# A change to a kernel

A Trainium2 kernel in Tile. Each change is traced through the code before it is run; then its result is given, and at the end why.

## The inputs

From the reference program:

~~~python
D_MODEL = 1024
BATCH = 1
SEQ = 1024
DEPTH = 1
HG_HEADS = 4
HG_DK = 128
HG_DV = 128
HG_CHUNK = 64
HG_QK_WIDTH = HG_HEADS * HG_DK
HG_V_WIDTH = HG_HEADS * HG_DV
ATT_Q_HEADS = 8
ATT_KV_HEADS = 2
ATT_GROUP = ATT_Q_HEADS // ATT_KV_HEADS
ATT_HEAD_DIM = 64
ATT_Q_WIDTH = ATT_Q_HEADS * ATT_HEAD_DIM
ATT_KV_WIDTH = ATT_KV_HEADS * ATT_HEAD_DIM
WINDOW = 128
ATT_BLOCK = 128
PROJ_SIZES = (HG_QK_WIDTH, HG_QK_WIDTH, HG_V_WIDTH, HG_V_WIDTH,
              ATT_Q_WIDTH, ATT_KV_WIDTH, ATT_KV_WIDTH, D_MODEL, D_MODEL)
PROJ_WIDTH = sum(PROJ_SIZES)
N_GROUPS = 4
EXPERTS_PER_GROUP = 8
N_EXPERTS = N_GROUPS * EXPERTS_PER_GROUP
TOP_K_IN_GROUP = 2
D_EXPERT = 512
MOE_BLOCK = 256
DN_ALPHA = (2.0 * DEPTH) ** 0.25
DN_BETA = (8.0 * DEPTH) ** -0.25
LN_EPS = 1e-5
RMS_EPS = 1e-6
NEG_INF = -1e30
kernel_name = "hybrid_hgrn2_swa_hiermoe_deepnorm"
_drawn_inputs = setup_inputs
def setup_inputs(seed: int = 0) -> dict:
    key = jax.random.key(seed)
    ks = jax.random.split(key, 20)
    n = jax.random.normal
    f32 = jnp.float32
    L = DEPTH
    return {
        "x": n(ks[0], (BATCH, SEQ, D_MODEL), f32),
        "lb_logits": 0.1 * n(ks[1], (DEPTH + 1, HG_QK_WIDTH), f32),
        "w_in": n(ks[2], (L, D_MODEL, PROJ_WIDTH), f32) * D_MODEL ** -0.5,
        "hg_norm_w": 1.0 + 0.02 * n(ks[3], (L, HG_DV), f32),
        "sinks": 0.5 * n(ks[4], (L, ATT_Q_HEADS), f32),
        "w_branch_a": n(ks[5], (L, HG_V_WIDTH, D_MODEL), f32) * HG_V_WIDTH ** -0.5,
        "w_branch_b": n(ks[6], (L, ATT_Q_WIDTH, D_MODEL), f32) * ATT_Q_WIDTH ** -0.5,
        "w_out": n(ks[7], (L, D_MODEL, D_MODEL), f32) * (D_MODEL ** -0.5 * DN_BETA),
        "ln1_g": 1.0 + 0.02 * n(ks[8], (L, D_MODEL), f32),
        "ln1_b": 0.02 * n(ks[9], (L, D_MODEL), f32),
        "router_group_w": n(ks[10], (L, D_MODEL, N_GROUPS), f32) * D_MODEL ** -0.5,
        "router_group_b": 0.01 * n(ks[11], (L, N_GROUPS), f32),
        "router_expert_w": n(ks[12], (L, D_MODEL, N_EXPERTS), f32) * D_MODEL ** -0.5,
        "router_expert_b": 0.01 * n(ks[13], (L, N_EXPERTS), f32),
        "w_exp_gate": n(ks[14], (L, N_EXPERTS, D_MODEL, D_EXPERT), f32) * D_MODEL ** -0.5,
        "w_exp_up": n(ks[15], (L, N_EXPERTS, D_MODEL, D_EXPERT), f32) * D_MODEL ** -0.5,
        "w_exp_down": n(ks[16], (L, N_EXPERTS, D_EXPERT, D_MODEL), f32) * (D_EXPERT ** -0.5 * DN_BETA),
        "ln2_g": 1.0 + 0.02 * n(ks[17], (L, D_MODEL), f32),
        "ln2_b": 0.02 * n(ks[18], (L, D_MODEL), f32),
    }
def setup_inputs(seed=0):
    import zlib
    import numpy as np
    out = dict(_drawn_inputs(seed))
    spreads = {}
    factors = {'lb_logits': 7.395,
     'hg_norm_w': 22.478,
     'sinks': 19.7,
     'router_group_b': 25.445,
     'router_expert_b': 5.706,
     'ln2_g': 8.265,
     'ln2_b': 8.349}
    for name, (base, spread) in spreads.items():
        noise = np.random.default_rng([zlib.crc32(name.encode()), seed]).standard_normal(out[name].shape)
        drawn = base * np.exp(spread * noise) if base else spread * noise
        out[name] = __import__('jax').numpy.asarray(drawn.astype(out[name].dtype))
    for name, factor in factors.items():
        out[name] = (out[name] * factor).astype(out[name].dtype)
    return out
~~~

## The kernel

This version passes the check below. Parts that the changes do not touch are left out, as marked.

~~~python
import numpy as np
import concourse.bass as bass
import concourse.tile as tile
from concourse import mybir
F32 = mybir.dt.float32
F32R = mybir.dt.float32r
I32 = mybir.dt.int32
AF = mybir.ActivationFunctionType
ALU = mybir.AluOpType
AX = mybir.AxisListType
PSUM = bass.MemoryType.PSUM
DRAM = bass.MemoryType.DRAM
T = 1024
D = 1024
NE = 32
# ... lines 16 to 20 left out
LAST = (7, 15, 23, 31)
ORDER = tuple(e for e in range(NE) if e not in LAST) + LAST
RUNS = [slice(b, b + 32) for b in range(0, 128, 32)]
LEVELS = (64, 32, 16, 8, 4, 2, 1)
def constants():
# ... lines 26 to 33 left out
    parts["slot"] = np.tile(np.arange(128)[None, :], (128, 1))
# ... lines 35 to 42 left out
    where, at, arrays = {}, 0, []
    for k, a in parts.items():
# ... lines 45 to 47 left out
        arrays.append(a)
# ... lines 49 to 51 left out
class Builder:
    S2 = {"ob", "as", "aph", "apl", "ach", "acl", "oT", "hq", "hk", "hl", "hv", "hg", "hkd", "hkT", "hqb", "hst", "hE", "hS", "hsq", "ho",
          "rxT", "rlT", "hh", "hth", "htl"}
    NQ = 18
    NX = 9
    NRAW = 14
    LA = 3
# ... lines 59 to 61 left out
    def tile(self, shape, dt, tag, bufs, name=None):
# ... lines 63 to 69 left out
    def q8(self, shape, dt=F32, name="q8"):
        return self.tile(shape, dt, "q8", self.NQ, name)
    def q4(self, shape, pair, dt=F32):
        if pair in self.pairs:
            t = self.pairs.pop(pair)[:, 1024:2048]
# ... lines 75 to 119 left out
    def setup(self):
        nc, a = self.nc, self.a
        nc.scalar.preload_act_table_set("natural_log_exp_and_others")
        self.const = self.tile([128, NCORE], F32, "base", 1, "const")
        self.mhalf = self.tile([128, 8], F32, "base", 1, "mhalf")
# ... lines 125 to 127 left out
        self.zd = dr.tile([T, D], F32, name="zd")
# ... lines 129 to 151 left out
    def split_x(self, half, raws):
        self.xh.append([])
        self.xl.append([])
        for raw in raws:
            h, l = self.halved(raw)
            self.xh[half].append(h)
            self.xl[half].append(l)
# ... lines 159 to 198 left out
    def weave(main, filler, total, start=0.0):
        fed, t = 0.0, 0.0
        for i, fn in enumerate(main):
# ... lines 202 to 204 left out
            fn()
        while t is not None:
            t = next(filler, None)
    def att_proj(self):
# ... lines 209 to 212 left out
        x0.append(self.load_x(0, 1))
        raw.append(self.wload_half(2048, 1))
# ... lines 215 to 226 left out
        def first():
            w, xs = [], self.split_x(0, x0)
            gens = [self.proj_T(w, ct, 0) for ct in range(2)]
            for j in range(4):
                next(xs)
                if j % 2 == 0:
                    w.append(self.wsplit_half(raw[j // 2]))
# ... lines 234 to 239 left out
        w = first()
# ... lines 241 to 252 left out
        for half in range(2):
# ... lines 254 to 259 left out
            vts.append(vt)
# ... lines 261 to 266 left out
    def attention(self):
        nc = self.nc
        lo, hi = slice(0, 64), slice(64, 128)
        V = {}
# ... lines 271 to 321 left out
        def turn(n, g):
            s = V.pop(("s", n, g))
# ... lines 324 to 336 left out
        def values(n, g):
            o_ps = self.bank("pa", (128, 4, 128))
            todo = [(b, p) for b, parts in V.pop(("p", n, g)) for p in parts]
            for j in range(2):
                for k, (b, p) in enumerate(todo):
                    nc.tensor.matmul(o_ps[:, 2 * j:2 * j + 2], self.av[:, b, j], p[:, 2 * j:2 * j + 2],
                                     start=k == 0, stop=k == len(todo) - 1)
# ... lines 344 to 349 left out
            if g:
                self.store_T(V.pop(("o", n)), self.obd, n)
# ... lines 352 to 358 left out
        return [fn for _, fn in sorted(groups, key=lambda t: t[0])]
# ... lines 360 to 383 left out
        self.nw = self.tile([128, 128], F32, "base", 1, "nw")
        nc.sync.dma_start(self.nw, a["norm_w"].partition_broadcast(128))
    def stream(self):
# ... lines 387 to 389 left out
        raws = [self.wload(cols.pop(0)), self.wload(cols.pop(0))]
        w = self.wsplit(raws.pop(0))
        for p in plan:
# ... lines 393 to 397 left out
            w = self.wsplit(raws.pop(0)) if raws else None
            if cols:
                raws.append(self.wload(cols.pop(0)))
# ... lines 401 to 455 left out
    def hgrn(self):
        nc = self.nc
        mm = nc.tensor.matmul
        V = {}
# ... lines 460 to 469 left out
        def load(n):
            t0 = slice(n * 128, n * 128 + 128)
            for nm, src in (("hl", self.hl[:, :, t0]), ("hk", self.hk[:, :, t0]), ("hq", self.hq[:, :, t0]),
                            ("hv", self.hv[t0].rearrange("p (h k) -> p h k", h=4)),
                            ("hg", self.hg[t0].rearrange("p (h k) -> p h k", h=4))):
                V[nm, n] = self.tile([128, 4, 128], F32, nm, 2)
                nc.sync.dma_start(V[nm, n], src)
# ... lines 477 to 503 left out
        def level(n, h, pp, shift):
            e, st = V.pop(("e", n, h)), V["st", n]
# ... lines 506 to 513 left out
            def post():
# ... lines 515 to 521 left out
            return post
# ... lines 523 to 527 left out
        def levels(n, hs):
# ... lines 529 to 531 left out
            for post in posts:
                post()
# ... lines 534 to 553 left out
        def state(n):
            kd, v, ebl = V.pop(("kd", n)), V["hv", n], V["d", n][2]
# ... lines 556 to 566 left out
        def output(n):
            st, v, qb, gt = V.pop(("st", n)), V["hv", n], V["d", n][1], V["hg", n]
# ... lines 569 to 582 left out
        def out(n):
            self.out_T(V.pop(("o", n)).rearrange("p h d -> p (h d)"), self.oad, n, "pb")
        none = lambda: None
        groups = []
        for n in range(8):
            at = 4 * n
            groups += [(at, lambda n=n: (prep_diag(n), prep_levels(n, (1, 2))), lambda n=n: levels(n, (1, 2))),
                       (at + 1, lambda n=n: prep_levels(n, (4, 8)), lambda n=n: levels(n, (4, 8))),
                       (at + 2, lambda n=n: (n < 7 and load(n + 1), prep_levels(n, (16, 32))), lambda n=n: levels(n, (16, 32))),
# ... lines 592 to 595 left out
        load(0)
# ... lines 597 to 608 left out
    def mixing_loads(self):
# ... lines 610 to 623 left out
        def load_gates(half, jt):
            self.gates[jt] = []
            for b in range(2):
                g = self.st2()
                nc.sync.dma_start(g, self.gated[8 * b + jt, :, half * 512:half * 512 + 512])
                self.gates[jt].append(g)
        return load_wab, load_o, load_gates
    def at(self, b, fn, first=False):
        d = self.stages.setdefault(b, [])
        d.insert(0 if first else len(d), fn)
    def halves(self, dst, key, raw, eng=None):
        dst[key] = self.halved(raw, eng)
    def mixing_start(self):
        load_wab, load_o, load_gates = self.loads = self.mixing_loads()
        def first():
            for j in range(4):
                load_o(-2, 0, "ba"[j // 2], j % 2)
        def second():
            for fn in self.stages.pop(-2):
                fn()
# ... lines 644 to 646 left out
        def third():
            for fn in self.stages.pop(-2):
                fn()
            load_wab(2, 1)
        return first, second, third
    def mixing(self):
# ... lines 653 to 668 left out
        wo, xr, mg, u, before = {}, {}, {}, {}, {}
        wab, ot, gates, stages, halves = self.wab, self.ot, self.gates, self.stages, self.halves
        load_wab, load_o, load_gates = self.loads
        def at(d, b, fn):
            d.setdefault(b, []).append(fn)
# ... lines 674 to 681 left out
        def branch(half, jt):
            pss = []
            h, l = wab.pop(jt)
            for b, nm in enumerate("ab"):
# ... lines 686 to 689 left out
                pss.append(ps)
# ... lines 691 to 694 left out
            def post():
                ga, gb = gates.pop(jt)
# ... lines 697 to 701 left out
            return post
        def project(b, i, c):
# ... lines 704 to 713 left out
            def post():
# ... lines 715 to 721 left out
            return post
        def norm(b, i, t, mv):
            for c in range(2):
                self.scale(t, mv, g1, b1, c)
            self.at(b + 2 * (i < 7), lambda: store(i, t))
# ... lines 727 to 729 left out
            for n, d in enumerate(batch[1]):
                fn = self.batch[n]
                if n < 2:
                    self.at(b + d, lambda fn=fn: fn(i, t))
                elif i == batch[0][-1]:
                    self.late_stages.setdefault(b + d, []).append(fn)
        def store(i, t):
            for d in (self.x1d, self.zd):
                nc.sync.dma_start(d[i * 128:i * 128 + 128, :], t)
        main = []
        for half in range(2):
            b0 = 16 * half
            for jt in range(8):
                main.append(lambda b, half=half, jt=jt: branch(half, jt))
# ... lines 744 to 747 left out
            for i in range(4 * half, 4 * half + 4):
                bi = b0 + 8 + 2 * (i % 4)
                for c in range(2):
                    main.append(lambda b, i=i, c=c: project(b, i, c))
# ... lines 752 to 757 left out
        for b in range(24, 31):
            if b != 27:
                at(before, b, lambda b: self.fetch())
        at(before, 6, lambda b: constants())
        tick, gen = 0, None
        while tick < 2 * len(main) or stages or self.late_stages:
            post = None
            if tick < 2 * len(main):
                if tick % 2 == 0:
                    for fn in before.pop(tick // 2, []):
                        fn(tick // 2)
                    gen = main[tick // 2](tick // 2)
                    next(gen)
                else:
                    post = self.run(gen)
            due = stages.get(tick, [])
            while due:
                due.pop(0)()
            stages.pop(tick, None)
            if post:
                post()
            for fn in self.late_stages.pop(tick, []):
                fn()
            self.warm(self.WARM.get(tick, 0))
            tick += 1
            if tick >= 2 * len(main) - 1:
                for _ in range(2 if tick < 2 * len(main) + 1 else 1):
                    self.fetch(True)
# ... lines 786 to 799 left out
    def small(self, n, nm, bufs=1):
        return self.tile([128] + (list(n) if isinstance(n, tuple) else [n]), F32, "r" + nm, bufs)
    BATCHES = ((0, 1), (4, 5, 6, 10, 14)), ((2, 3), (4, 5, 6, 10, 14)), ((4, 5), (2, 3, 4, 6, 7)), ((6, 7), (1, 2, 2, 3, 4))
    def router(self, batch):
        nc, vec, t = self.nc, self.nc.vector, self.small
        V = {}
# ... lines 806 to 808 left out
        def turn(i, x1):
            V["xT", i] = []
            for j in range(2):
# ... lines 812 to 816 left out
                V["xT", i].append(xT)
        def logits(i, _):
            lg = self.pa[0:36, 0:128]
            for j, xT in enumerate(V.pop(("xT", i))):
# ... lines 821 to 831 left out
        def choose():
# ... lines 833 to 847 left out
            for j in range(2):
                ms.append(first_max(em, 32, "ab"[j], eid[:, :, j:j + 1]))
# ... lines 850 to 857 left out
            sums = [self.asum]
            for k in range(n):
                new = t(32, "sum", 6)
                if sums[-1] is None:
                    vec.tensor_copy(new, asg[:, k])
                else:
                    vec.tensor_add(new, sums[-1], asg[:, k])
                sums.append(new)
            self.asum = sums[-1]
            vec.tensor_reduce(gs, ge, axis=AX.X, op=ALU.add)
            V["r"] = asg, oh, sums, gs, d
        def place():
            asg, oh, sums, gs, d = V["r"]
            b0 = batch[0]
            rk = self.pa[:, 288:288 + 32 * n].rearrange("p (n c) -> p n c", n=n)
            for k in range(n):
                nc.tensor.matmul(rk[:, k], self.c("lt"), asg[:, k], start=True, stop=sums[k] is None)
                if sums[k] is not None:
                    nc.tensor.matmul(rk[:, k], self.c("ones"), sums[k], start=False, stop=True)
            wt = self.wt[:, b0:b0 + n]
            pay = self.x4([128, n, 2, 2, 32], F32, "rpay")
            for k in range(n):
                vec.tensor_scalar(pay[:, k, :, 0], oh[:, k], self.c("tok")[:, b0 + k:b0 + k + 1], None, op0=ALU.mult)
            den = t((n, 1), "den")
            vec.tensor_scalar(den, d, ALPHA, ALPHA, op0=ALU.mult, op1=ALU.add)
            vec.tensor_mul(den, den, gs)
            vec.reciprocal(wt[:, :, 0:1], den)
            vec.tensor_mul(wt[:, :, 1:2], wt[:, :, 0:1], d)
            rr = t((n, 2, 32), "rr", 1)
            for j in range(2):
                vec.tensor_mul(rr[:, :, j], oh[:, :, j], rk)
            vec.tensor_reduce(self.rank[:, b0:b0 + n], rr, axis=AX.X, op=ALU.add)
            at = self.x4([128, n, 2, 128], F32, "rat")
            for k in range(n):
                for j in range(2):
                    vec.tensor_scalar(pay[:, k, j, 1], oh[:, k, j], wt[:, k, j:j + 1], None, op0=ALU.mult)
            for k in range(n):
                for j in range(2):
                    vec.tensor_scalar(at[:, k, j], self.c("slot"), self.rank[:, b0 + k, j:j + 1], None, op0=ALU.is_equal)
            V["t"] = at, pay
        def enter():
            at, pay = V["t"]
            for k in range(n):
                for j in range(2):
                    nc.tensor.matmul(self.table, at[:, k, j], pay[:, k, j].rearrange("p c e -> p (c e)"),
                                     start=batch[k] + j == 0, stop=batch[k] == 7 and j == 1)
        return turn, logits, choose, place, enter
    def slots(self):
        nc = self.nc
        self.xg = [self.x4(name=f"xg{i}") for i in range(2)]
        for t in self.xg:
            nc.gpsimd.memset(t, 0.0)
        self.gi = self.tile([128, 32], I32, "base", 1, "gi")
        self.tw = self.tile([128, 32], F32, "base", 1, "tw")
        nc.vector.tensor_scalar(self.gi, self.table[:, 0:32], FAR, None, op0=ALU.add)
        nc.vector.tensor_copy(self.tw, self.table[:, 32:64])
        for e in range(2):
            self.gather(e)
        self.V = {}
        for i in range(self.LA):
            self.halve(i)
        cn = self.pa[:, 416:448]
        nc.tensor.matmul(cn, self.c("ones"), self.asum, start=True, stop=True)
        mx = self.tile([128, 1], F32, "cmx", 1)
        nc.vector.tensor_reduce(mx, cn, axis=AX.X, op=ALU.max)
        self.most = self.tile([128, 1], I32, "base", 1, "cmi")
        nc.vector.tensor_copy(self.most, mx)
        self.warm(20)
    def column(self, t, e):
        x = ORDER[e]
        return t[:, x:x + 1]
    def gather(self, e):
        if e < NE:
            self.gather_rows(self.xg[e % 2], self.x1d, e)
    def gather_rows(self, to, rows, e):
        self.nc.gpsimd.indirect_dma_start(to, None, rows, bass.IndirectOffsetOnAxis(ap=self.column(self.gi, e), axis=0),
                                          bounds_check=T - 1, oob_is_err=False)
    def accumulate(self, idx, y):
        self.nc.gpsimd.indirect_dma_start(self.zd, bass.IndirectOffsetOnAxis(ap=idx, axis=0), y, None,
                                          bounds_check=T - 1, oob_is_err=False, compute_op=ALU.add)
    def first_pieces(self):
        self.pieces = []
        def gu(e):
            self.pieces.extend((e, m, kp) for m in ("w_g", "w_u") for kp in range(4))
        def d(e):
            self.pieces.extend((e, "w_d", k) for k in range(4))
        gu(0)
        for e in range(NE - 1):
            gu(e + 1)
            d(e)
        d(NE - 1)
        self.raws, self.fetched = {}, []
    def whole(self, e, m):
        return e == NE - 1 or e == NE - 2 and m != "w_d"
    def fetch(self, first=False):
        n = len(self.fetched)
        if 2 * n >= len(self.pieces) or first and n >= self.NRAW:
            return
        e, m, k = self.pieces[2 * n]
        r = self.q8([128, 2, D] if m == "w_d" else [128, 4, 512], name="er")
        ins = self.nc.sync.dma_start(r, self.a[m][ORDER[e], k // 2])
        if n >= self.DEEP:
            self.after(ins, self.fetched[n - self.DEEP])
        self.fetched.append(ins)
        self.raws[n] = r
    DEEP = 4
    def after(self, ins, other, why="order"):
        D_ = mybir.DependencyInfo(mybir.DependencyClass.Sync, mybir.DependencyReason.DATA)
        self.tc.add_manual_dep(getattr(ins, "ins", ins), getattr(other, "ins", other).name, D_, reason=why)
    def turn_x(self, e):
        nc = self.nc
        if e >= NE:
            return
        x = self.xg[e % 2]
        pss = []
        for j in range(2):
            ps = self.bank("pb", (128, 4, 128))
            for k in range(4):
                nc.tensor.transpose(ps[:, k], x[:, (4 * j + k) * 128:(4 * j + k + 1) * 128], self.c("ident"))
            pss.append(ps)
        def post():
            whole = self.whole(e, "w_g")
            xh = self.x4([128, 8, 128], F32 if whole else F32R, "xh")
            xl = None if whole else self.x4([128, 8, 128], F32R, "xl")
            for j, ps in enumerate(pss):
                if whole:
                    nc.scalar.copy(xh[:, 4 * j:4 * j + 4], ps)
                else:
                    self.split(xh[:, 4 * j:4 * j + 4], xl[:, 4 * j:4 * j + 4], ps)
            self.V["x", e] = xh, xl
            self.gather(e + 2)
        return post
    def turn_h(self, e):
        nc = self.nc
        hh = self.V.pop(("h", e))
        ps = self.bank("pb", (128, 4, 128))
        for k in range(4):
            nc.tensor.transpose(ps[:, k], hh[:, k * 128:k * 128 + 128], self.c("ident"))
        def post():
            if self.whole(e, "w_d"):
                th, tl = self.tile([128, 4, 128], F32, "hth", 2), None
                nc.scalar.copy(th, ps)
            else:
                th = self.tile([128, 4, 128], F32R, "hth", 2)
                tl = self.tile([128, 4, 128], F32R, "htl", 2)
                self.split(th, tl, ps)
            self.V["hT", e] = th, tl
        return post
    def product(self, out, xh, xl, h, l, start, stop):
        if l is None:
            self.nc.tensor.matmul(out, xh, h, start=start, stop=stop)
        else:
            self.mm3(out, xh, xl, h, l, start, stop)
    def piece(self, e, m, k):
        nc = self.nc
        part = lambda t, *i: None if t is None else t[(slice(None),) + i]
        if m == "w_d":
            th, tl = self.V["hT", e]
            if k == 0:
                self.V["d", e] = self.bank("mm"), self.bank("mm")
            if e == NE - 1:
                if k < 3:
                    return None
                todo = [(c, j) for c in range(2) for j in range(4)]
            else:
                todo = [(c, k) for c in range(2)]
            for c, j in todo:
                h, l = self.V["w", e, m, j]
                cs = slice(512 * c, 512 * c + 512)
                self.product(self.V["d", e][c], th[:, j], part(tl, j), h[:, 0, cs], part(l, 0, cs), j == 0, j == 3)
            return (lambda: self.result(e)) if k == 3 else None
        h, l = self.V.pop(("w", e, m, k))
        if k == 0:
            self.V[m, e] = self.bank("mm")
        ps = self.V[m, e]
        xh, xl = self.V["x", e]
        for i in range(2):
            self.product(ps, xh[:, 2 * k + i], part(xl, 2 * k + i), h[:, i], part(l, i), k + i == 0, k == 3 and i == 1)
        if k < 3:
            return None
        def post():
            if m == "w_g":
                hh = self.tile([128, 512], F32, "hh", 2)
                nc.scalar.activation(hh, ps, AF.Silu)
                self.V["h", e] = hh
            else:
                hh = self.V["h", e]
                nc.vector.tensor_mul(hh, hh, ps)
        return post
    def result(self, e):
        nc = self.nc
        pss = self.V.pop(("d", e))
        tw = self.column(self.tw, e)
        if e >= NE - len(LAST):
            self.finish(e, pss, tw)
            return
        y = self.x4(name="y")
        for j, ps in enumerate(pss):
            nc.scalar.activation(y[:, j * 512:j * 512 + 512], ps, AF.Copy, scale=tw)
        self.accumulate(self.column(self.gi, e), y)
    def halve(self, i):
        if i >= len(self.pieces):
            return
        raw = self.raws[i // 2]
# ... lines 1062 to 1069 stand in the diff
        self.warm(6)
        post()
        self.steps = {}
        def turn(i, fn):
            post = fn()
            self.step(i + 1, post)
        at = {p: i for i, p in enumerate(self.pieces)}
        turns = {3: [lambda: self.turn_x(1)]}
        for e in range(NE):
            g = at[e, "w_u", 3] + 4
            turns.setdefault(g, []).append(lambda e=e: self.turn_h(e))
            if e + 2 < NE:
                turns.setdefault(at[e, "w_d", 1], []).append(lambda e=e: self.turn_x(e + 2))
# ... lines 1083 to 1098 stand in the diff
            self.now = min(self.steps)
            for fn in self.steps.pop(self.now):
                fn()
    def final(self, first):
        nc = self.nc
        self.zs, self.zf, self.stores = [], {}, []
        def constants():
            self.g2 = self.bcast("ln2_g", "x4")
# ... lines 1107 to 1113 stand in the diff
            self.gather_rows(self.zf[e], self.zd, e)
        def sums(i):
            s = self.tile([128, 1], F32, "fs", 3)
            nc.scalar.activation(self.x4(name="w"), self.zs[i], AF.Copy, accum_out=s)
            return s
        def store(i):
# ... lines 1120 to 1130 stand in the diff
        if s.shape[1] == 2:
            vec.tensor_scalar(m, s[:, 0:1], s[:, 1:2], -1.0 / D, op0=ALU.add, op1=ALU.mult)
        else:
            vec.tensor_scalar(m, s, -1.0 / D, None, op0=ALU.mult)
        def square():
            nc.scalar.activation(self.x4(name="w"), z, AF.Square, bias=m, accum_out=v)
        def gain():
            self.rsqrt(v, 1.0 / D, LN_EPS / ALPHA ** 2)
            vec.scalar_tensor_tensor(z, z, m, self.g2, op0=ALU.add, op1=ALU.mult)
        def shift():
            vec.scalar_tensor_tensor(z, z, v, self.b2, op0=ALU.mult, op1=ALU.add)
            then()
        for n, fn in ((1, square), (2, gain), (4, shift)):
            self.step(self.now + n, fn)
    def finish(self, e, pss, tw):
        nc = self.nc
        z, s = self.zf[e], self.tile([128, 2], F32, "fs2", 3)
        for j, ps in enumerate(pss):
            c = slice(j * 512, j * 512 + 512)
            nc.vector.scalar_tensor_tensor(z[:, c], ps, tw, z[:, c], op0=ALU.mult, op1=ALU.add, accum_out=s[:, j:j + 1])
        def write():
            ins = nc.gpsimd.indirect_dma_start(self.a["out"], bass.IndirectOffsetOnAxis(ap=self.column(self.gi, e), axis=0), z, None,
                                               bounds_check=T - 1, oob_is_err=False)
            for other in self.stores:
                self.after(ins, other)
        self.norm2(z, s, lambda: self.step(max(self.stored, self.now), write) if self.now < self.stored else write())
    def overflow(self):
        tc, nc = self.tc, self.nc
        rv = nc.values_load(self.most[0:1, 0:1], min_val=0, max_val=T, skip_runtime_bounds_check_because="counts of T tokens")
        with tc.If(rv > 128):
            with tc.For_i(128, rv, 128):
                self.next_places()
                with tc.For_i(0, NE, 1) as e:
                    self.more(e)
    def next_places(self):
        nc, vec = self.nc, self.nc.vector
        vec.tensor_scalar(self.rank, self.rank, -128.0, None, op0=ALU.add)
        tab = self.bank("tb", (128, 64))
        for i in range(8):
            for j in range(2):
                oh = self.small(32, "ooh")
                vec.tensor_scalar(oh, self.c("low"), self.eid[:, i, j:j + 1], None, op0=ALU.is_equal)
                pay = self.small((2, 32), "opay")
                vec.tensor_scalar(pay[:, 0], oh, self.c("tok")[:, i:i + 1], None, op0=ALU.mult)
                vec.tensor_scalar(pay[:, 1], oh, self.wt[:, i, j:j + 1], None, op0=ALU.mult)
                at = self.small(128, "oat", 1)
                vec.tensor_scalar(at, self.c("slot"), self.rank[:, i, j:j + 1], None, op0=ALU.is_equal)
                nc.tensor.matmul(tab, at, pay.rearrange("p c e -> p (c e)"), start=i + j == 0, stop=i == 7 and j == 1)
        out = self.small(64, "otab", 1)
        vec.tensor_scalar(out[:, 0:32], tab[:, 0:32], FAR, None, op0=ALU.add)
        vec.tensor_copy(out[:, 32:64], tab[:, 32:64])
        nc.sync.dma_start(self.tab, out)
    def more(self, e):
        nc = self.nc
        tb = self.tile([128, 2, 1], F32, "otb", 1)
        nc.sync.dma_start(tb, self.tab.rearrange("p (c e) -> p c e", c=2)[:, :, bass.ds(e, 1)])
        ix = self.tile([128, 1], I32, "oix", 1)
        nc.vector.tensor_copy(ix, tb[:, 0])
        x = self.x4()
        nc.vector.memset(x, 0.0)
        nc.gpsimd.indirect_dma_start(x, None, self.x1d, bass.IndirectOffsetOnAxis(ap=ix, axis=0),
                                     bounds_check=T - 1, oob_is_err=False)
        xT = self.x4([128, 8, 128])
        for j in range(2):
            ps = self.bank("pb", (128, 4, 128))
            for k in range(4):
                nc.tensor.transpose(ps[:, k], x[:, (4 * j + k) * 128:(4 * j + k + 1) * 128], self.c("ident"))
            nc.scalar.copy(xT[:, 4 * j:4 * j + 4], ps)
        out = []
        for nm in ("w_g", "w_u"):
            ps = self.bank("mm")
            for k in range(8):
                w = self.st2()
                nc.sync.dma_start(w, self.a[nm][bass.ds(e, 1), k // 4].rearrange("o p i c -> (o p) i c")[:, k % 4])
                nc.tensor.matmul(ps, xT[:, k], w, start=k == 0, stop=k == 7)
            out.append(ps)
        hh = self.tile([128, 512], F32, "hh", 2)
        nc.scalar.activation(hh, out[0], AF.Silu)
        nc.vector.tensor_mul(hh, hh, out[1])
        ps = self.bank("pb", (128, 4, 128))
# ... lines 1211 to 1215 left out
        for j in range(2):
            ps = self.bank("mm")
            for k in range(4):
                w = self.st2()
                wv = self.a["w_d"][bass.ds(e, 1), k // 2].rearrange("o p i c -> (o p) i c")
# ... lines 1221 to 1224 left out
    def build(self):
        pool = self.tc.tile_pool
        with pool(name="base", bufs=1) as self.base, pool(name="dr", bufs=1, space=DRAM) as self.dr:
# ... lines 1228 to 1238 left out
            with pool(name="sb2", bufs=1, reuse_waits="tile") as self.sb, \
                    pool(name="ps2", bufs=1, space=PSUM, reuse_waits="tile") as self.ps, self.pe_order():
                groups = self.hgrn()
                for n, fn in zip((8, 6, 4), self.mixing_start()):
                    groups.insert(len(groups) - n, fn)
# ... lines 1244 to 1255 left out
def blocks(w):
    n = 2048 // w.shape[2]
    return np.ascontiguousarray(w.reshape(NE, 2, n, 128, w.shape[2]).transpose(0, 1, 3, 2, 4))
def arrays(inputs):
    f = {k: np.ascontiguousarray(v) for k, v in inputs.items()}
    return {
# ... lines 1262 to 1276 left out
        "w_d": blocks(f["w_exp_down"][0]),
# ... lines 1278 to 1292 left out
~~~

## The check

Each version is built for the chip and then run in the instruction-level simulator with its race detector on. The run must end, and the outputs must be finite and agree with the reference within bounds. A version can fail by a data race, a semaphore race, a deadlock, NaN or inf, wrong values, a read of memory that it has not written, or a refusal by the build. The simulator fills memory that was never written with NaN and refuses most reads of bytes that still belong to an earlier tile. Tile gives a tile its slot at its first write; tiles of one tag take their slots in the order in which the code first writes them, while other ready work may be reordered; a deadlock over slots is found when the kernel is built. The race detector takes semaphore waits and drains, with what follows from them, as order. Queue order serves between TensorE's matmuls and transposes, except in the row-tile case below; on another engine it does not order a compute instruction's write after an earlier compute instruction's read, whatever the distance. It also counts as data races, when nothing orders them, two engines on one PSUM bank and 32-partition quadrant, reads included; two matmuls from different row tiles of one tiling mode into one bank and quadrant; and two Pool instructions in which different Q7 cores both read or both write the same 16 partitions, the cores being counted from each operand's start partition. A wait on an engine's compute instruction covers its earlier compute instructions. Most reads of SBUF or PSUM bytes last written under another tensor's name are refused, padding included.

## Change 1, to the kernel above

~~~diff
--- before.py
+++ after.py
@@ -1062,8 +1062,9 @@
         n = raw.shape[1] // 2
         raw = raw[:, n * (i % 2):n * (i % 2) + n]
         self.V[("w",) + self.pieces[i]] = (raw, None) if self.whole(*self.pieces[i][:2]) else self.halved(raw)
-    def step(self, at, fn):
-        self.steps.setdefault(int(at), []).append(fn)
+    def step(self, at, fn, urgent=False):
+        fns = self.steps.setdefault(int(at), [])
+        fns.insert(0 if urgent else len(fns), fn)
     def moe(self):
         n = len(self.pieces)
         post = self.turn_x(0)
@@ -1083,16 +1084,17 @@
         first = at[NE - len(LAST) - 1, "w_d", 3]
         self.final(first)
         for i in range(n):
-            self.halve(i + self.LA)
             self.now = i
-            for fn in self.steps.pop(i, []):
+            todo = [lambda: self.halve(i + self.LA)]
+            todo[i <= first and 1:0] = self.steps.pop(i, [])
+            for fn in todo:
                 fn()
             for fn in turns.pop(i, []):
                 turn(i, fn)
             post = self.piece(*self.pieces[i])
             if post:
-                self.step(i + 1 + (i < n - 4), post)
-            if i % 2 and (i > first + 1 or 2 * len(self.fetched) < first + 20):
+                self.step(i + 1 + (i < n - 4), post, i > first)
+            if i % 2 and (i > first + 1 or 2 * len(self.fetched) < first + 26):
                 for _ in range(1 if i < first + 4 else 2):
                     self.fetch()
         while self.steps:
@@ -1107,7 +1109,7 @@
             self.b2 = self.bcast("ln2_b", "x4")
         def load(i):
             z = self.q4([128, D], ("z", i // 2))
-            nc.sync.dma_start(z, self.zd[i * 128:i * 128 + 128, :])
+            nc.gpsimd.dma_start(z, self.zd[i * 128:i * 128 + 128, :])
             self.zs.append(z)
         def rows(e):
             self.zf[e] = self.q4([128, D], ("zf", e // 2))
@@ -1120,11 +1122,11 @@
             self.stores.append(nc.sync.dma_start(self.a["out"][i * 128:i * 128 + 128, :], self.zs[i]))
         self.step(first - 1, constants)
         for i in range(8):
-            self.step(first + 3 + 2 * (i // 2), lambda i=i: load(i))
-            self.step(first + 18 + 2.4 * i, lambda i=i: self.step(self.now + 1, lambda s=sums(i): self.norm2(self.zs[i], s, lambda: store(i))))
+            self.step(first + 3 + i // 2, lambda i=i: load(i))
+            self.step(first + 17 + 2.4 * i, lambda i=i: self.step(self.now + 1, lambda s=sums(i): self.norm2(self.zs[i], s, lambda: store(i))))
         for j in range(len(LAST)):
-            self.step(first + 4 + j, lambda j=j: rows(NE - len(LAST) + j))
-        self.stored = int(first + 18 + 2.4 * 7) + 6
+            self.step(first + 7 + j, lambda j=j: rows(NE - len(LAST) + j))
+        self.stored = int(first + 17 + 2.4 * 7) + 6
     def norm2(self, z, s, then):
         nc, vec = self.nc, self.nc.vector
         m, v = self.tile([128, 1], F32, "fm", 4), self.tile([128, 1], F32, "fv", 4)
~~~

### Trace

1. Diff hunks, in order.
 - `step` gains `urgent`, which inserts at the front of the list.
 - The loop of `moe` builds `todo` from `halve` and the due steps. Piece posts become urgent for `i > first`, and the fetch limit goes from `first + 20` to `first + 26` (tag `q8`, 18 slots).
 - `load(i)` moves from the sync queue to the gpsimd queue (DRAM tile `zd`, `q8` through `q4`).
 - Loads go to `first + 3 + i // 2`, sums one step earlier, rows to `first + 7 + j`, and `stored` drops by one.

2. Numbers. `first_pieces` gives 8 + 31·12 + 4 = 384 pieces. Expert e ≤ 30 has its `w_d` k=3 at 12e + 19, so `first` = 12·27 + 19 = 343. gu(29) is 344..351, d(28) 352..355, gu(30) 356..363, d(29) 364..367, gu(31) 368..375, d(30) 376..379, d(31) 380..383.

3. Does the slice do what it should? For `i <= first`, `True and 1` is 1, and `todo[1:0] = steps` inserts after `halve`. For later i, `todo[False:0]` inserts before it. The lambda reads `i` within its own iteration, so no index is shifted.

4. Does an urgent post overtake something it needs? `finish(28)` runs at 355 + 2 = 357, after `rows(28)` at 350. `finish(29)` runs at 369, rows at 351. `finish(30)` runs at 381 and `finish(31)` at 384, rows at 352 and 353. For expert 31, `tensor_mul` is at 377, `turn_h` at 379, its post at 380, and the use of `hT` at 383. All operands have been named by then.

5. Do the final writes still follow the stores? Sums of i=7 are at int(376.8) = 376, `norm2` at 377, shift and store at 381. `stored` = 376 + 6 = 382. `write` for 28 and 29 is at 382 with all eight stores in `self.stores`, and `self.after(ins, other)` adds Sync edges. Closed.

6. Can a load on the Pool queue read `zd` before an accumulate lands? `result(27)` is traced at 343 + 2 = 345 and the first load at 346. The Trainium skill, on DMA, says two DMAs on one queue are not ordered and that the completion semaphore is what orders them. `zd` is a tile of the `dr` pool, so the read-after-write is tracked and a wait generated. Loads copy F32 to F32, legal on that queue. LAST holds one expert per group, so a token has at most one of them and the zd rows are complete for it.

7. How many `q8` slots do raws take? `fetch(True)` caps the start at `NRAW` = 14; part of the mixing tail is left out, so 14 is taken. At odd i before the fetch, 2·len = 27 + i. The old limit 363 stops after i=335 with 182 raws. The new limit 369 stops after i=341 with 185. Both resume at 345: one there, two at 347, two at 349. New totals are 186, 188, 190; old totals are 183, 185, 187.

8. Which tiles can leave? The body of `halved` is left out. It takes 1024 columns and yields two results. Four pieces of these in flight are 32 KiB, which with 18·8 + 9·4 = 180 KiB already in `q8` and `x4` hardly fits elsewhere; 14 raws and 4 piece tiles give exactly `NQ` = 18. So one `q8` slot per halved piece is the likely reading. A piece tile already written is released by its matmuls. A raw not fully halved needs a `q8` tile that stands later in the tag's order.

9. Test the count on the old code. At 349: raws 176..186 are 11, z pairs 2, zf pairs 2: 15. At 351, after halving 354: raws 177..188 are 12, plus 3 + 2 = 17. At 353: raws 178..190 are 13, plus 6 = 19, but 178..181 are gu(30), which `whole` uses unhalved, and everything up to piece 355 is already halved. Their matmuls can run and free them, so 15 are really held. The model agrees with a version that passes.

10. The new code with the same count.
 - 346: raws 174..185 are 12, z pair 0 makes 13. `halve(349)` frees raw 174.
 - 347: z pair 1; `halve(350)`; two fetches: raws 175..187 are 13, plus 2 = 15.
 - 348: z pair 2 makes 16; `halve(351)` frees raw 175.
 - 349: z pair 3 gives 12 + 4 = 16; `halve(352)`; two fetches: raws 176..189 are 14, plus 4 = 18. The last one fits only after the piece tiles 350, 351 and 352 have been released, which their matmuls allow.
 - 350: steps come before `halve`, so `rows(28)` asks for `self.q4([128, D], ("zf", e // 2))`, a new `q8` tile: the 19th.

11. Can any of the 18 leave first? Raw 176 holds pieces 352 and 353; its second half is read by `halve(353)`, whose result tile stands behind zf in the tag order. Raw 177 likewise. Raws 178 and later are read directly or halved only from piece 356 on. The whole ones wait for x of expert 30 and for TensorE to pass pieces 353..355, which lack their halves. `pe_order` is left out; its name suggests that TensorE keeps code order where it is used, and the same is likely for `moe`, whose wrapper is left out too.

12. Can a z pair be finished early, since sums and norms need no weights? Pair 0 needs `norm2` of z0, traced at 361. The first `fm` write before it is that of `finish(28)` at 357, and its `square` at 358 writes an `x4` tile before `sums(0)` at 360. Tiles of one tag are first written in code order. That `m` reads `s`, which `finish(28)` computes from `self.zf[28]`, the very tile without a slot. The cycle closes: zf waits for a z or a raw, z waits for the norm of zf, and the raws wait for halves behind zf.

13. Does it depend on the count of raws? With one raw fewer held at 350, zf takes slot 18 and `halve(353)` is the 19th request, which blocks the same way. With two fewer it would fit. If halves lived under another tag, raw 176 could leave and the cycle would open; step 8 makes that unlikely.

14. Weighing. Slice, posts, writes and the Pool-queue loads hold. The earlier z loads together with three more raws ask for 19 `q8` tiles where 18 exist, with no release that does not pass through the waiting tile. The forecast is a slot deadlock found at build, the residual doubt being the unseen `halved` and the start count.

Verdict before the run: it deadlocks (chance of passing: 21 in 100).

### Result

The version deadlocked.

~~~text
DeadlockException: Deadlock detected!
Tile zf_12896 (needed by I-12899, InstDMACopy from kernel.py::933) is waiting for a slot of tag 'q8' of pool 'base' (bufs=18); all of that tag's slots are held by er_12554, er_12574, er_12607, er_12641, er_12672, er_12692, er_12715, er_12735, er_12768, er_12835, er_12861, er_12863, er_12892, er_12894, z_12837, z_12849, z_12865, z_12880.
If the tiles on a line above must be live at the same time, raise bufs= for their tag or give some of them another tag.
  line 1292, in kernel: with tile.TileContext(nc) as tc:
~~~

## Trying a fix

Steps 10 to 12 found it: the fourteen er tiles are raws 176 to 189, the four z tiles the pairs, zf_12896 the tile of rows(28). Slots are also needed behind it, for a second zf and halves 353 to 355, so the resumed fetches must total 188 until then.

~~~diff
--- before.py
+++ after.py
@@ -1095,6 +1095,6 @@
             if post:
                 self.step(i + 1 + (i < n - 4), post, i > first)
-            if i % 2 and (i > first + 1 or 2 * len(self.fetched) < first + 26):
-                for _ in range(1 if i < first + 4 else 2):
+            if i % 2 and (i > first + 3 or 2 * len(self.fetched) < first + 26):
+                for _ in range(1 if i < first + 10 else 2):
                     self.fetch()
         while self.steps:
~~~

The early 185 fetches stay; totals are then 186, 187 and 188 after 347, 349 and 351. At halve(355), raws 177 to 187, four z, two zf and the new half make exactly 18. Fetches at 353 and 355 finish the 192, the last ones waiting on direct matmuls of gu(30). The margin is zero and rests on the unseen halved taking one q8 slot; a second fault in x4 or PSUM order is possible but less likely. Chance of passing: 82 in 100.

The patched version passed the check.

The pass confirms that later fetches clear the deadlock; it was not run on a chip. The patch cures the fault for the check, giving up the fetch at 345 and one of the two at each of 347, 349 and 351. "so the resumed fetches must total 188 until then" is wrong: 188 bounds all fetches, and only three of them are resumed. The count that gives it guesses at `halved`. The pass does not prove the zero margin, nor either changed line alone.

## Why change 1 failed

The check's text gives the rule: tiles of one tag are first written in code order, so while one tile waits, a slot stays held if its holder's release needs that tile or one of the tag named later. Before the change an exact fit protected these lines. At i = 352 `halve(355)` came before the fourth z pair: raws 177..188, three z, two zf and, if `halved` takes one slot of `q8`, the new half made 18.

On a chip. The build stops while the instructions are being ordered, so no program exists and nothing reaches a chip.

The trace in hindsight. Steps 10 to 12 decided it and hold, but one claim of step 13 does not. Step 7 took the start count of 14 from partly unprinted code, and the fourteen `er` tiles agree with it. Step 8 guessed the body of `halved`; the message names no half tile, and the pass of the patched version agrees with one `q8` slot per halved piece without proving it. Step 11 read TensorE order from the name `pe_order`. Step 13's "With two fewer it would fit" holds only through 351. By the trace's own count, two fetches at 351 bring raws 177..189, 13 of them, beside four z and one zf, which is 18. `rows(30)` at 352 then asks for the 19th ahead of `halve(355)`, which raw 177 and the matmuls before `finish(28)` need, so that variant blocks as well; it was not run. The patched version instead holds the total at 188 until after 352. The trace named no second fault, and the runs showed none.

To carry over. When loads into a shared tag move earlier or a prefetch limit rises, count that tag's live tiles at each new request in code order, and ask whether any holder can be released without the waiting tile or one of the tag named after it.
